# A change to a kernel

A Trainium2 kernel in raw Bass. Each change is traced through the code before it is run; then its result is given, and at the end why.

## The inputs

From the reference program:

~~~python
D_MODEL = 1024
BATCH = 1
SEQ = 256
DEPTH = 2
EPS = 1e-6
D_FF = -(-8 * D_MODEL // (3 * 256)) * 256
POOL_WINDOWS = (2, 4, 8, 16)
POOL_WIDTH = D_MODEL // 2
POOL_GROUP = POOL_WIDTH // len(POOL_WINDOWS)
HGRN_HEADS = 4
HGRN_DK = 128
HGRN_DV = (D_MODEL // 2) // HGRN_HEADS
HGRN_CHUNK = 64
HGRN_KW = HGRN_HEADS * HGRN_DK
HGRN_VW = HGRN_HEADS * HGRN_DV
HYB_IN = POOL_WIDTH + 2 * HGRN_KW + 2 * HGRN_VW
HYB_OUT = POOL_WIDTH + HGRN_VW
DIL_GROUPS = ((128, 1), (512, 4), (2048, 16))
ATT_HEADS_PER_GROUP = 8
ATT_HEAD_DIM = 64
ATT_GROUP_WIDTH = ATT_HEADS_PER_GROUP * ATT_HEAD_DIM
N_ATT_HEADS = len(DIL_GROUPS) * ATT_HEADS_PER_GROUP
ATT_QKV = 3 * len(DIL_GROUPS) * ATT_GROUP_WIDTH
ATT_OUT = ATT_GROUP_WIDTH
REL_BUCKETS = 32
REL_MAX_DIST = 2048
N_HYB = (DEPTH + 1) // 2
N_ATT = DEPTH // 2
HEAD_DIM = 128
BLOCK = 128
GRID_W = 64
NEG_INF = -1e30
RET_HEADS = D_MODEL // 256
RET_DK = 128
RET_DV = 256
RET_CHUNK = 128
RET_THETA = 10000.0
SWA_KV_HEADS = 2
def setup_inputs(seed=0):
    out = dict(first_inputs(seed))
    for name, value in second_inputs(seed + 1).items():
        if name != "x":
            out[name + "_2"] = value
    return out
def setup_inputs(seed=0):
    import zlib
    import numpy as np
    out = dict(_drawn_inputs(seed))
    spreads = {}
    factors = {'ret_norm_2': 4.264,
     'swa_q_norm_2': 8.0,
     'swa_k_norm_2': 8.0,
     'swa_sink_2': 8.0,
     'ax_q_norm_2': 8.0,
     'ax_k_norm_2': 8.0}
    for name, (base, spread) in spreads.items():
        noise = np.random.default_rng([zlib.crc32(name.encode()), seed]).standard_normal(out[name].shape)
        drawn = base * np.exp(spread * noise) if base else spread * noise
        out[name] = __import__('jax').numpy.asarray(drawn.astype(out[name].dtype))
    for name, factor in factors.items():
        out[name] = (out[name] * factor).astype(out[name].dtype)
    return out
~~~

## The kernel

This version passes the check below. Parts that the changes do not touch are left out, as marked.

~~~python
from contextlib import ExitStack
import concourse.bass as bass
from concourse import mybir
F32 = mybir.dt.float32
F32R = mybir.dt.float32r
ALU = mybir.AluOpType
ACT = mybir.ActivationFunctionType
AX = mybir.AxisListType.X
P = 128
S = 256
D = 1024
KD = D // P
# ... lines 13 to 27 left out
PHASES = [("hyb_in", 10), ("hyb_out", 4), ("ffn0", 3 * NG1), ("qkv", 18), ("att_out", 2), ("ffn1", 3 * NG1),
          ("even_in", 18), ("even_out", 8), ("mlp0", 2 * NG2), ("odd_in", 6), ("odd_out", 4), ("mlp1", 2 * NG2)]
FIRST, _n = {}, 0
# ... lines 31 to 37 left out
    FIRST[_name] = _n
# ... lines 39 to 41 left out
BLOCK0 = {"hyb_in": 0, "qkv": 5, "even_in": 14, "odd_in": 23}
# ... lines 43 to 56 left out
band_in lb_step lb_act pool_d pool_dc pool_y pool_yc
# ... lines 58 to 66 left out
def program(nc, t):
    with ExitStack() as ctx:
# ... lines 69 to 92 left out
        with ExitStack() as first:
            ada_ring = sb(first, "ada_ring", [P, 4, D])
            acc_a = sb(first, "acc_a", [P, D])
# ... lines 96 to 112 left out
            with ExitStack() as r:
                f1 = sb(r, "f1", [P, 12, S])
                tok1 = sb(r, "tok1", [P, 2, 1024])
                bandqk = sb(r, "bandqk", [P, 2048])
# ... lines 117 to 121 left out
                pooled = sb(r, "pooled", [P, 4, S])
# ... lines 123 to 161 left out
        def flat(bank, n=2):
            return ps[:, bank:bank + n, :].rearrange("p a b -> p (a b)")
# ... lines 164 to 230 left out
        def dl_tile1(hd):
            return flat(3 + 3 * hd)[:, 0:768]
        def dl_tile0(hd):
            return ps[:, 5, P:512] if hd else flat(3, 3)[:, 768:1152]
# ... lines 235 to 242 left out
        def hgrn_level(lv):
            m = 2 ** lv // 2
            bufs = [(bandqk[:, 0:1024], bandqk[:, 1024:2048]),
                    (pooled[:, :, :].rearrange("p a b -> p (a b)"), sq1[:, :, :].rearrange("p a b -> p (a b)"))]
# ... lines 247 to 253 left out
        def hgrn_factors(lv):
            if lv % 2 or lv == 0:
                return bandqk[:, 0:1024], bandqk[:, 1024:2048]
            return pooled[:, :, :].rearrange("p a b -> p (a b)"), sq1[:, :, :].rearrange("p a b -> p (a b)")
# ... lines 258 to 274 left out
        def _(sp):
# ... lines 276 to 336 left out
            proj(FIRST["hyb_in"] + 4, t["hyb_w_in"][0], HYB[2:])
# ... lines 338 to 430 left out
        def _(act):
            A = nc.scalar
            def split(H, it=0):
                if isinstance(it, int) and H >= HALVES:
                    return
                n, h = H // 2, H % 2
                if h == 0:
                    act.wait_ge(raw_in[slot(n)], in_count(n) + 16 * it)
                if H >= 4:
                    act.wait_ge(s["pe_used"], H - 3 + 12 * it)
                A.copy(whi[:, H % 4, :], raw[:, slot(n), h * HALF:(h + 1) * HALF]).then_inc(s["hi_ready"], 1)
            def evac(b, done, kind, dst, f, tok, it=0, per=0):
                act.wait_ge(s["pe_used"], done + 12 * it)
                pair = pair_of(b)
                if kind == "B":
                    out = f[:, bass.ds(dst + per * it, 4), :].rearrange("p a (i t) -> p a i t", i=2)
                    A.copy(out, unpaired(flat(pair), 4)).then_inc(s["proj_free"], 1)
                elif kind == "A":
                    A.copy(tok[:, :, dst:dst + 512].rearrange("p a (i t) -> p a i t", i=2),
                           unpaired(flat(pair), 2)).then_inc(s["proj_free"], 1)
                else:
                    A.copy(f[:, dst[0]:dst[0] + 2, :].rearrange("p a (i t) -> p a i t", i=2),
                           unpaired(ps[:, pair, :], 2))
                    A.copy(tok[:, :, dst[1]:dst[1] + 256].rearrange("p a (i t) -> p a i t", i=2),
# ... lines 455 to 526 left out
            def pre(j):
                if j < 4:
                    act.wait_ge(s["mod_ready"], KD + j)
                for k in range(KD):
                    if j < 4 and k % 2:
                        act.wait_ge(s["h32_ready"], 4 * (j - 1) + k // 2 + 1)
                        A.copy(hhi[:, k, :], h32_slot(j, k)).then_inc(s["hhi_ready"], 1)
# ... lines 534 to 547 left out
            def swiglu(n, call):
                H0, G = 2 * n, NG1 * call
                def body(g, it=0, before=range(2), after=range(2, 6)):
# ... lines 551 to 560 left out
                    A.copy(hidhi1[:, g % 2, :], hid1[:, g % 2, :]).then_inc(s["hhid_hi"], 1)
# ... lines 562 to 574 left out
            def swiglu_summed(n):
# ... lines 576 to 579 left out
                def high(g, it=0):
# ... lines 581 to 583 left out
                    A.copy(hidhi1[:, g % 2, :], hid1[:, g % 2, :]).then_inc(s["hhid_hi"], 1)
# ... lines 585 to 614 left out
                def body(g, it=0, splits=range(4)):
                    early = isinstance(it, int) and g < 3
                    act.wait_ge(s["msum"], G + g + 1 + 3 * it)
                    A.activation(tmp2[:, g % 3, :], tmp2[:, g % 3, :], ACT.Relu).then_inc(s["mrelu"], 1)
                    act.wait_ge(s["mrelu"], G + g + 1 + 3 * it)
                    if not early:
                        act.wait_ge(s["pe_used"], H0 + 4 * g - 6 + 12 * it)
                    A.activation(hid2[:, g % 3, :], tmp2[:, g % 3, :], ACT.Square).then_inc(s["mhid"], 1)
                    A.activation(hidhi2[:, g % 3, :], tmp2[:, g % 3, :], ACT.Square).then_inc(s["mhid_hi"], 1)
                    for q in splits:
                        split(H0 + 6 + 4 * g + q, it)
                for q in range(2):
                    split(H0 + 4 + q)
                for g in range(3):
                    body(g)
                with act.Fori(1, iters) as i:
                    for g in range(3):
                        body(g, i)
                for g in range(3 * iters, NG2):
                    body(g, 0, SPLITS.get(g, range(4)))
            act.dma_start(cols[:, :], t["cols"]).then_inc(s["cols_in"], 16)
            act.dma_start(vtab[:, :], t["vtab"]).then_inc(s["const_in"], 16)
            act.wait_ge(s["cols_in"], 16)
            A.activation(sc[:, :], col("c", 0, 8), ACT.Silu).then_inc(s["sil_c"], 1)
            tables(LN_EXP)
            act.wait_ge(s["one_ready"], 1)
            act.wait_ge(s["x_in"], 16)
            for tt in range(2):
                r = small[:, 5, 3 + tt:4 + tt]
                A.activation(xn1[:, tt, :], x[:, tt, :], ACT.Square, accum_out=stat[:, 4 + tt:5 + tt]) \
                    .then_inc(s["ssq_x"], 2)
                act.wait_ge(s["ssq_x"], 2 * tt + 2)
                rsqrt(r, stat[:, 4 + tt:5 + tt], 1.0 / D, s["act_step"], tt + 1, s["root_x"])
            small_n[0] += 2
            act.wait_ge(s["root_x"], 2)
            A.activation(xn1[:, 1, :], x[:, 1, :], ACT.Copy, scale=small[:, 5, 4:5]).then_inc(s["diag_ready"], 1)
            def table_row(g):
                act.wait_ge(s["vec_dil"], 3 + g)
                A.activation(vrow[:, g * VLEN_DIL:(g + 1) * VLEN_DIL], ps[0:8, 4 + g % 2, 0:VLEN_DIL], ACT.Copy,
                             scale=1.0 / DIL_SCALE).then_inc(s["vec_dil_c"], 1)
            for k in range(KD):
                split(k)
                if k == 5:
                    table_row(0)
                    table_row(1)
                if k == 7:
                    act.dma_start(bandqk[:, :], t["band"]).then_inc(s["band_in"], 16)
                    act.dma_start(poolw[:, :, :], t["pool_w"][0].rearrange("g c d -> c g d")).then_inc(s["band_in"], 16)
                if k == 0:
                    act.wait_ge(s["turned"], KD)
                act.wait_ge(s["mod_ready"], k + 1)
                if k >= 4:
                    act.wait_ge(s["hlo_ready"], k - 3)
                A.activation(h32_slot(0, k), turned_ps(0, k), ACT.Identity, bias=shcol[:, 0, k:k + 1],
                             scale=scol[:, 0, k:k + 1])
                A.activation(hhi[:, k, :], turned_ps(0, k), ACT.Identity, bias=shcol[:, 0, k:k + 1],
                             scale=scol[:, 0, k:k + 1]).then_inc(s["hhi_ready"], 1)
                if k == 6:
                    table_row(2)
                    act.wait_ge(s["vec_dil"], 3 + DG)
                    A.copy(vrow[:, 3 * VLEN_DIL:], ps[0:8, 5, :]).then_inc(s["vec_dil_c"], 1)
                    act.wait_ge(s["vec_dil_c"], 4)
                    act.dma_start(t["vec_dil"].rearrange("g h n -> h g n"),
                                  vrow[:, 0:3 * VLEN_DIL].rearrange("h (g n) -> h g n", g=3)).then_inc(s["vec_out"], 16)
                    act.dma_start(t["vec_swa"], vrow[:, 3 * VLEN_DIL:]).then_inc(s["vec_out"], 16)
            act.wait_ge(s["lb_step"], 1)
            A.activation(stat[:, 12:16], stat[:, 8:12], ACT.Exp).then_inc(s["lb_act"], 1)
            fl = f1[:, :, :].rearrange("p a b -> p (a b)")
            split(8)
            split(9)
            evac(0, KD, "A", HYB[0][2], f1, tok1)
            act.dma_start(masks[:, :, :], t["masks"]).then_inc(s["cols_in"], 16)
            evac(1, KD, "B", HYB[1][2], f1, tok1)
            split(10)
            split(11)
            act.wait_ge(s["vec_out"], 32)
            act.wait_ge(s["proj_free"], 2)
            A.activation(sq1[:, :, :].rearrange("p a b -> p (a b)"), fl[:, 1024:2048], ACT.Sigmoid,
                         scale=-1.0).then_inc(s["sig_ready"], 1)
            split(12)
# ... lines 695 to 703 stand in the diff
                a = h * S
                A.activation(bandqk[:, 1024 + a:1024 + a + S], sq1[:, h, :], ACT.Copy, scale=small[:, 4, 4 + h:5 + h])
# ... lines 706 to 715 stand in the diff
                A.activation(y1[:, g, :], ps[:, 6 + g // 2, (g % 2) * S:(g % 2 + 1) * S], ACT.Copy,
                             scale=col("pool_scale", g)).then_inc(s["pool_yc"], 1)
            def level_copies(lv):
                (q4, k4), (qn, kn), _ = hgrn_level(lv)
                act.wait_ge(s["hg_prep"], 2)
                if lv > 1:
                    act.wait_ge(s["hg_scores"], lv)
                    act.wait_ge(s["hg_step"], lv - 1)
                    act.wait_ge(s["hg_copied"], lv - 1)
                A.copy(qn[:, :, 0, :], q4[:, :, 0, :])
                A.copy(kn[:, :, 1, :], k4[:, :, 1, :]).then_inc(s["hg_copied"], 1)
            def merge_blocks(lv):
                m = 2 ** lv // 2
                act.wait_ge(s["hg_scores"], lv + 1)
                act.wait_ge(s["hg_masked"], 5)
                scores = ps[:, hgrn_bank(lv), :].rearrange("p (a b) -> p a b", a=8)
                for i in range(P // (2 * m)):
                    r, c = slice(2 * m * i, 2 * m * i + m), slice(2 * m * i + m, 2 * m * (i + 1))
                    ins = A.copy(att1[r, :, c], scores[r, :, m * i:m * (i + 1)])
                ins.then_inc(s["hg_merged"], 1)
            for i in range(8):
                if i:
                    level_copies(i)
                if i - 1 >= 5:
                    merge_blocks(i - 1)
                if i == 4:
                    evac(3, 2 * FIRST["hyb_in"] + 16, "A", 512, f1, tok1)
                if i < 7:
                    split(2 * FIRST["hyb_in"] + 16 + i)
            evac(4, 2 * FIRST["hyb_in"] + 20, "B", 8, f1, tok1)
            act.wait_ge(s["pool_yc"], 4)
            A.copy(hhi[:, 0:4, :].rearrange("p a b -> p (a b)"),
                   y1[:, 0:4, :].rearrange("p a b -> p (a b)")).then_inc(s["hyb_hi"], 1)
            merge_blocks(7)
            act.wait_ge(s["hg_scores"], NM + 1)
            A.copy(att1o[:, :, :].rearrange("p a b -> p (a b)"), ps[:, 2, :]).then_inc(s["hg_merged"], 1)
            act.wait_ge(s["proj_free"], 5)
            A.activation(fl[:, 2048:3072], fl[:, 2048:3072], ACT.Silu).then_inc(s["sig_ready"], 1)
            tables(LN_EXP)
            split(2 * FIRST["hyb_in"] + 23)
            for c in range(2):
                act.wait_ge(s["hg_o"], c + 1)
                A.activation(sq1[:, 2 * c:2 * c + 2, :].rearrange("p a b -> p (a b)"), ps[:, c, :], ACT.Square) \
                    .then_inc(s["hg_sq"], 1)
            split(2 * FIRST["hyb_out"] + 4)
            for c in range(2):
                act.wait_ge(s["hg_ssq"], c + 1)
                rsqrt(pooled[:, 2 * c:2 * c + 2, :].rearrange("p a b -> p (a b)"), ps[:, 2 + c, :], 1.0 / P,
                      s["hg_ln"], c + 1, s["hg_r"])
            split(2 * FIRST["hyb_out"] + 5)
            for c in range(2):
                act.wait_ge(s["hg_fin"], c + 1)
                A.copy(hhi[:, 4 + 2 * c:6 + 2 * c, :].rearrange("p a b -> p (a b)"),
                       y1[:, 4 + 2 * c:6 + 2 * c, :].rearrange("p a b -> p (a b)")).then_inc(s["hyb_hi"], 1)
            for q in range(2, 6):
                split(2 * FIRST["hyb_out"] + 4 + q)
            norms(1)
            pre(1)
            swiglu(FIRST["ffn0"], 0)
            norms(2)
            pre(2)
            with act.Fori(0, 2) as i:
                proj("qkv", QKV_B, f2, tok2, 0, i, 12)
            proj("qkv", QKV_A[0:2], f2, tok2, 6)
            def dl_exp(p, hd, tt):
                a, n, k = (0, 768, 4 * p + 2 * hd) if tt else (768, 384, 4 * p + 2 * hd + 1)
                act.wait_ge(s["dl_z"], k + 1)
                A.activation(prob2[:, p % 2, hd, a:a + n], prob2[:, p % 2, hd, a:a + n], ACT.Exp, scale=-1.0,
                             bias=small[:, 0, k:k + 1], accum_out=small[:, 1, k:k + 1]).then_inc(s["dl_e"], 1)
            def dl_copy(p, i):
                j0, j1 = dl_unit(i)
                act.wait_ge(s["dl_t"], 5 * p + i + 1)
                A.copy(pt2[:, j0 * P:j1 * P], dl_turned(p, i)).then_inc(s["dl_tc"], 1)
            def dl_hi(p):
                act.wait_ge(s["dl_y"], p + 1)
                A.copy(hhi[:, p, :], yd).then_inc(s["dl_yhi"], 1)
            HV = 2 * FIRST["qkv"] + 32
            split(HV + 4)
            split(HV + 5)
            dl_exp(0, 0, 1)
# ... lines 796 to 838 left out
            def sw_khi(i):
                act.wait_ge(s["nr_done"], i + 1)
                A.copy(qkhi[:, i, :], f3l[:, SWA_CHUNKS[i]:SWA_CHUNKS[i] + 512]).then_inc(s["qkv_hi"], 1)
# ... lines 842 to 849 left out
            def sw_copy(h):
# ... lines 851 to 853 left out
                A.copy(pt3[:, h % 2, :], ps[:, 2, :]).then_inc(s["sw_tc"], 1)
            def sw_yhi(i):
                act.wait_ge(s["sw_o"], 2 * i + 2)
                A.copy(yhi3[:, 2 * i:2 * i + 2, :].rearrange("p a b -> p (a b)"), ps[:, 3, :]).then_inc(s["sw_hi"], 1)
# ... lines 858 to 870 left out
            def ret_hi(h):
                act.wait_ge(s["rt_g"], h + 1)
                A.copy(hhi[:, 2 * h:2 * h + 2, :].rearrange("p a b -> p (a b)"),
# ... lines 874 to 1008 left out
            def ax_hi(i):
                act.wait_ge(s["ax_roped"], i + 1)
                A.copy(qkhi[:, i, :], f3l[:, AX_CHUNKS[i]:AX_CHUNKS[i] + 512]).then_inc(s["ax_khi"], 1)
# ... lines 1012 to 1019 left out
            def ax_copy(h):
# ... lines 1021 to 1023 left out
                A.copy(pt4[:, h % 2, :], ps[:, 2, :]).then_inc(s["ax_tc"], 1)
            def ax_yhi(i):
                act.wait_ge(s["ax_o"], 2 * i + 2)
                A.copy(y3[i], ps[:, 3, :]).then_inc(s["ax_hi"], 1)
# ... lines 1028 to 1030 left out
            A.copy(f3[:, 8:10, :].rearrange("p a (i t) -> p a i t", i=2), unpaired(ps[:, 4, :], 2)) \
# ... lines 1032 to 1060 left out
            A.copy(tok3[:, :, 0:256].rearrange("p a (i t) -> p a i t", i=2), unpaired(ps[:, 7, :], 2)) \
# ... lines 1062 to 1097 left out
        def _(dve):
# ... lines 1099 to 1104 left out
            def split(H, it=0):
                if isinstance(it, int) and H >= HALVES:
                    return
                n, h = H // 2, H % 2
                dve.wait_ge(s["hi_ready"], H + 1 + 12 * it)
                V.tensor_tensor(wlo[:, H % 4, :], raw[:, slot(n), h * HALF:(h + 1) * HALF],
                                whi[:, H % 4, :].bitcast(F32), ALU.subtract).then_inc(s["lo_ready"], 1)
# ... lines 1112 to 1114 left out
            def gate_items(j, acc, ks):
                for k in ks:
                    l = GATE_ITEMS[j] + k
                    row = ada_landed(l)
                    if k == 0 and j < 2:
                        dve.wait_ge(s[f"wrow_in{j}"], 16)
                        ins = V.scalar_tensor_tensor(out=acc[:, :], in0=row, scalar=sc[:, k:k + 1], in1=gg[:, j, :],
                                                     op0=ALU.mult, op1=ALU.add)
                    elif k == 0:
                        ins = V.tensor_scalar(acc[:, :], row, sc[:, k:k + 1], None, ALU.mult)
                    else:
                        dve.wait_ge(s["ada_step"], l)
                        ins = V.scalar_tensor_tensor(out=acc[:, :], in0=row, scalar=sc[:, k:k + 1], in1=acc[:, :],
                                                     op0=ALU.mult, op1=ALU.add)
                    ins.then_inc(s["ada_step"], 1)
# ... lines 1130 to 1153 left out
            def gate_add(j, bank):
                dve.wait_ge(s["gates_sum"], j + 1)
                dve.wait_ge(s[f"wrow_in{j % 2}"], 16 * (j // 2 + 1))
                V.tensor_tensor(gg[:, j % 2, :], flat(bank), gg[:, j % 2, :], ALU.add).then_inc(s["gate_added"], 1)
# ... lines 1158 to 1164 left out
            def whole_gate(j, bank):
                dve.wait_ge(s["gates_sum"], j + 1)
                dve.wait_ge(s["grow_in"], 16 * (j + 1))
                V.tensor_tensor(gg[:, j, :], flat(bank), grow[:, :], ALU.mult).then_inc(s["gates_ready"], 1)
# ... lines 1169 to 1293 left out
            def swiglu(n, call, modulations=False):
                H0, G = 2 * n, NG1 * call
                def items(g, a, b):
# ... lines 1297 to 1299 left out
                    if g < 2:
                        gate_items(1, acc_b, r)
                    elif g < 6:
                        col_items(2, [8 * (g // 2 - 1) + k for k in r])
                    else:
                        gate_items(2, acc_a, r)
# ... lines 1306 to 1360 left out
                    low(g + 1, it)
                    split(H0 + 13 + 6 * g, it)
                split(H0 + 4)
                split(H0 + 5)
                gate_sum(0)
                split(H0 + 6)
                value_sum(0)
                split(H0 + 7)
                product(0)
                low(0)
                with dve.Fori(0, (NG1 - 1) // 2 - 1) as i:
                    body(0, i)
                    body(1, i)
                body(NG1 - 3)
                body(NG1 - 2)
                for q in range(2):
                    split(H0 + 6 * NG1 + q)
            def mlp(n, call, iters):
                H0, G = 2 * n, NG2 * call
                def up_sum(g, it=0):
                    dve.wait_ge(s["pe_used"], H0 + 2 if isinstance(it, int) and g == 0 else H0 + 4 * g + 12 * it)
                    V.tensor_reduce(in_order(tmp2[:, g % 3, :], 2), parts_of(UP_BANK[g % 3]), AX, ALU.add) \
                        .then_inc(s["msum"], 1)
                def body(g, it=0, splits=range(4)):
                    dve.wait_ge(s["mhid_hi"], G + g + 1 + 3 * it)
                    V.tensor_tensor(hidlo2[:, g % 3, :], hid2[:, g % 3, :], hidhi2[:, g % 3, :].bitcast(F32),
                                    ALU.subtract).then_inc(s["mhid_lo"], 1)
                    if isinstance(it, int) and g == NG2 - 2:
                        up_sum(g + 1, it)
                        for q in splits:
                            split(H0 + 6 + 4 * g + q, it)
                        return
                    for q in splits[:2]:
                        split(H0 + 6 + 4 * g + q, it)
                    if not isinstance(it, int) or g < NG2 - 1:
                        up_sum(g + 1, it)
                    for q in splits[2:]:
                        split(H0 + 6 + 4 * g + q, it)
                split(H0 + 4)
                up_sum(0)
                split(H0 + 5)
                with dve.Fori(0, iters) as i:
                    for g in range(3):
                        body(g, i)
                for g in range(3 * iters, NG2):
                    body(g, 0, SPLITS.get(g, range(4)))
            V.memset(ones[:, :], 1.0)
            V.memset(shcol[:, :, :], 0.0)
            V.memset(small[:, 5, :], EPS).then_inc(s["one_ready"], 1)
            dve.wait_ge(s["sil_c"], 1)
            dve.wait_ge(s["ident_in"], 16)
            spread = h321[:, :, :].rearrange("p a b -> p (a b)").rearrange("p (k n) -> p k n", k=KD)
            link(V.tensor_tensor(spread, bcast(ident[:, :], KD), sc[:, :].unsqueeze(2).to_broadcast([P, KD, P]),
                                 ALU.mult))
            dve.wait_ge(s["one_ready"], 1)
            V.tensor_copy(scol[:, 4:8, :].rearrange("p a b -> p (a b)"), col("g_two", 0, 32))
            link(V.tensor_scalar(col("ax_q"), col("ax_q"), HEAD_SCALE, None, ALU.mult))
            link(V.tensor_scalar(col("swa_q"), col("swa_q"), HEAD_SCALE, None, ALU.mult))
            link(V.tensor_scalar(col("b_scale", 0, 32), col("b_scale", 0, 32), 1.0, None, ALU.add))
            V.tensor_tensor(stat[:, 8:12], col("lb", 0, 4), col("lb", 0, 4), ALU.subtract).then_inc(s["lb_step"], 1)
            for nh in range(2):
                dve.wait_ge(s["vec_dil"], nh + 1)
                ins = V.tensor_copy(scrow[:, nh * 512:(nh + 1) * 512], ps[:, 6 + nh, :])
            ins.then_inc(s["dve_step"], 1)
            steps[0] += 1
            scaled_x(0)
            dve.wait_ge(s["dve_step"], steps[0])
            for k in range(KD):
                first_chunk(k)
                split(k)
                first_low(k)
            lbt = small[:, 4, :]
            dve.wait_ge(s["lb_act"], 1)
            link(V.reciprocal(lbt[:, 0:4], stat[:, 12:16]))
            link(V.tensor_tensor(lbt[:, 4:8], stat[:, 12:16], lbt[:, 0:4], ALU.mult))
            link(V.tensor_tensor(lbt[:, 0:4], lbt[:, 4:8], lbt[:, 4:8], ALU.subtract))
            link(V.tensor_scalar(lbt[:, 0:4], lbt[:, 0:4], 0.0, None, ALU.max))
            V.tensor_scalar(lbt[:, 4:8], lbt[:, 0:4], -1.0, 1.0, ALU.mult, ALU.add).then_inc(s["lb_done"], 1)
            QG = bandqk[:, 0:1024]
            fl = f1[:, :, :].rearrange("p a b -> p (a b)")
# ... lines 1441 to 1454 stand in the diff
                if lv:
                    dve.wait_ge(s["hg_masked"], lv)
                else:
                    dve.wait_ge(s["att_zero"], 1)
                    dve.wait_ge(s["cols_in"], 32)
                if lv == 0:
                    ins = V.copy_predicated(att1[:, :, :], bcast(masks[:, 0, :].bitcast(mybir.dt.uint32), 8),
                                            flat(hgrn_bank(0)).rearrange("p (a b) -> p a b", a=8))
                else:
                    m = 2 ** lv // 2
                    out = att1[:, :, :].rearrange("p a (b two m) -> p a b two m", two=2, m=m)[:, :, :, 1, :]
                    mask = later(masks[:, lv, :], lv).bitcast(mybir.dt.uint32)
                    ins = V.copy_predicated(out, mask.unsqueeze(1).to_broadcast([P, 8, 64 // m, m]),
                                            ps[:, hgrn_bank(lv), :].rearrange("p (a b m) -> p a b m", a=8, m=m))
                ins.then_inc(s["hg_masked"], 1)
            def level(lv):
                (q4, k4), (qn, kn), nb = hgrn_level(lv)
                m = 2 ** lv // 2
                if lv == 1:
                    dve.wait_ge(s["hg_prep"], 2)
                    dve.wait_ge(s["pool_y"], 1)
                else:
                    dve.wait_ge(s["hg_scores"], lv)
                    dve.wait_ge(s["hg_copied"], lv - 1)
                    dve.wait_ge(s["hg_step"], lv - 1)
                t3 = tot[0][:, 0:2 * nb].rearrange("p (b two) -> p b two", two=2)
                V.tensor_tensor(qn[:, :, 1, :], q4[:, :, 1, :], t3[:, :, 0:1].to_broadcast([P, nb, m]), ALU.mult)
                V.tensor_tensor(kn[:, :, 0, :], k4[:, :, 0, :], t3[:, :, 1:2].to_broadcast([P, nb, m]), ALU.mult)
                V.tensor_tensor(tot[1][:, 0:nb], t3[:, :, 0], t3[:, :, 1], ALU.mult).then_inc(s["hg_step"], 1)
                tot.reverse()
            for i in range(8):
                if i:
# ... lines 1487 to 1494 stand in the diff
                    col_items(1, (i - 4,))
                if i == 7:
# ... lines 1497 to 1502 stand in the diff
            split(2 * FIRST["hyb_out"] + 4)
            col_items(1, (7, 8))
            dve.wait_ge(s["sig_ready"], 4)
            for c in range(2):
                yv = y1[:, 4 + 2 * c:6 + 2 * c, :].rearrange("p a b -> p (a b)")
                dve.wait_ge(s["hg_r"], c + 1)
                link(V.scalar_tensor_tensor(out=yv, in0=ps[:, c, :], scalar=col("hgrn_norm"),
                                            in1=pooled[:, 2 * c:2 * c + 2, :].rearrange("p a b -> p (a b)"),
                                            op0=ALU.mult, op1=ALU.mult))
                V.tensor_tensor(yv, yv, fl[:, 2048 + 512 * c:2560 + 512 * c], ALU.mult).then_inc(s["hg_fin"], 1)
            for c in range(2):
                dve.wait_ge(s["hyb_hi"], c + 2)
                V.tensor_tensor(hlo[:, 4 + 2 * c:6 + 2 * c, :], y1[:, 4 + 2 * c:6 + 2 * c, :],
                                hhi[:, 4 + 2 * c:6 + 2 * c, :].bitcast(F32), ALU.subtract).then_inc(s["hyb_lo"], 1)
            split(2 * FIRST["hyb_out"] + 5)
            col_items(1, (9, 10))
            split(2 * FIRST["hyb_out"] + 6)
            col_items(1, (11,))
            split(2 * FIRST["hyb_out"] + 7)
            col_items(1, (12, 13))
            whole_gate(0, 2)
            col_items(1, (14, 15))
            split(2 * FIRST["hyb_out"] + 8)
            renew(1)
            split(2 * FIRST["hyb_out"] + 9)
            pre(1)
            swiglu(FIRST["ffn0"], 0, True)
            renew(2)
            pre(2)
            mod_gate(2, 2)
            for b in range(8):
                for q in range(4):
                    split(2 * (FIRST["qkv"] + 2 * b) + 4 + q)
                    if b < 4:
                        col_items(3, (4 * b + q,))
                    elif b < 6:
                        gate_items(3, acc_a, (4 * b + q - 16,))
            def dl_scores(p, hd):
                h = 2 * p + hd
                dve.wait_ge(DL_BIAS[hd], 16 * (p + 1))
                dve.wait_ge(s["dl_s"], p + 1)
                if p >= 2:
                    dve.wait_ge(s["dl_t"], 5 * (p - 2) + (5 if hd else 3))
                for tt, a, n in ((1, 0, 768), (0, 768, 384)):
                    k, w = 2 * h + 1 - tt, n // DG
                    src = (dl_tile1(hd) if tt else dl_tile0(hd)).rearrange("p (g s) -> p g s", g=DG)
                    out = prob2[:, p % 2, hd, a:a + n]
                    win = dbias[:, hd, :, w - 1:w]
                    win = bass.AP(win.tensor, win.offset, [list(win.ap[0]), list(win.ap[1]), [-1, w]])
                    V.tensor_tensor_reduce(out=out.rearrange("p (g s) -> p g s", g=DG), in0=src, in1=win,
                                           scale=-DIL_SCALE, scalar=3.0e38, op0=ALU.add, op1=ALU.min,
                                           accum_out=small[:, 0, k:k + 1]).then_inc(s["dl_z"], 1)
            def dl_copy(p, i):
                j0, j1 = dl_unit(i)
                dve.wait_ge(s["dl_t"], 5 * p + i + 1)
                V.tensor_copy(pt2[:, j0 * P:j1 * P], dl_turned(p, i)).then_inc(s["dl_td"], 1)
            def dl_rcp(p):
                dve.wait_ge(s["dl_e"], 4 * p + 4)
                V.reciprocal(small[:, 2, 4 * p:4 * p + 4], small[:, 1, 4 * p:4 * p + 4]).then_inc(s["dl_r"], 1)
            def dl_norm(p):
                dve.wait_ge(s["dl_o"], p + 1)
                V.tensor_tensor(yd, ps[:, 2, 0:S], pt2[:, 18 * P:20 * P], ALU.mult).then_inc(s["dl_y"], 1)
            def dl_lo(p):
                dve.wait_ge(s["dl_yhi"], p + 1)
                V.tensor_tensor(hlo[:, p, :], yd, hhi[:, p, :].bitcast(F32), ALU.subtract).then_inc(s["dl_ylo"], 1)
            HV = 2 * FIRST["qkv"] + 32
            gate_add(3, 3)
            split(HV + 4)
            split(HV + 5)
            dl_scores(0, 0)
            dl_scores(0, 1)
            split(HV + 6)
            split(HV + 7)
            for p in range(4):
                if p:
                    dl_norm(p - 1)
                dl_copy(p, 1)
                dl_rcp(p)
                if p:
                    dl_lo(p - 1)
# ... lines 1583 to 1899 left out
        def _(pe):
# ... lines 1901 to 2166 left out
            m.then_inc(s["pool_d"], 1)
# ... lines 2168 to 2194 left out
            for i in range(8):
# ... lines 2196 to 2198 left out
                proj_half(HYB[b][0], 2 * (b % 3), 2 * FIRST["hyb_in"] + 12 + i, i % 4)
                if i == 0:
                    pe.wait_ge(s["pool_dc"], 1)
                    for g in range(4):
                        m = mm(ps[:, 6 + g // 2, (g % 2) * S:(g % 2 + 1) * S], poolw[:, g, :], pooled[:, g, :])
# ... lines 2204 to 2234 left out
            sum_gates(acc_a, 0, 2)
# ... lines 2236 to 2240 left out
            sum_gates(acc_a, 0, 2)
# ... lines 2242 to 2247 left out
            sum_gates(acc_a, 0, 3)
# ... lines 2249 to 2726 left out
~~~

## The check

Each version is built for the chip and then run in the instruction-level simulator with its race detector on. The run must end, and the outputs must be finite and agree with the reference within bounds. A version can fail by a data race, a semaphore race, a deadlock, NaN or inf, wrong values, a read of memory that it has not written, or a refusal by the build. The simulator fills memory that was never written with NaN and refuses most reads of bytes that still belong to an earlier tile.

## Change 1, to the kernel above

~~~diff
--- before.py
+++ after.py
@@ -695,9 +695,6 @@
             act.wait_ge(s["sig_ready"], 1)
             A.activation(fl[:, 1024:2048], fl[:, 1024:2048], ACT.Sigmoid).then_inc(s["sig_ready"], 1)
             tables(SILU)
-            split(13)
-            act.wait_ge(s["pool_d"], 1)
-            A.copy(pooled[:, :, :].rearrange("p a b -> p (a b)"), flat(6)).then_inc(s["pool_dc"], 1)
             act.wait_ge(s["lb_done"], 1)
             act.wait_ge(s["sig_ready"], 2)
             for h in range(HL):
@@ -706,10 +703,13 @@
                 ins = A.activation(fl[:, 1024 + a:1024 + a + S], fl[:, 1024 + a:1024 + a + S], ACT.Identity,
                                    bias=small[:, 4, h:h + 1], scale=small[:, 4, 4 + h:5 + h])
             ins.then_inc(s["hg_prep"], 1)
-            split(14)
             evac(2, 2 * FIRST["hyb_in"] + 12, HYB[2][0], HYB[2][2], f1, tok1)
             act.wait_ge(s["proj_free"], 3)
             A.activation(fl[:, 0:1024], fl[:, 0:1024], ACT.Silu).then_inc(s["sig_ready"], 1)
+            act.wait_ge(s["pool_d"], 1)
+            A.copy(pooled[:, :, :].rearrange("p a b -> p (a b)"), flat(6)).then_inc(s["pool_dc"], 1)
+            split(13)
+            split(14)
             split(15)
             act.wait_ge(s["pool_y"], 1)
             for g in range(4):
@@ -1441,14 +1441,17 @@
             split(8)
             split(9)
             split(10)
-            for k in range(4):
-                gate_items(0, acc_a, (k,))
-                split(11 + k)
+            gate_items(0, acc_a, (0,))
+            split(11)
+            gate_items(0, acc_a, (1,))
+            split(12)
+            gate_items(0, acc_a, (2, 3))
             dve.wait_ge(s["hg_prep"], 1)
             dve.wait_ge(s["sig_ready"], 3)
             V.tensor_tensor(QG, fl[:, 0:1024], fl[:, 1024:2048], ALU.mult).then_inc(s["hg_prep"], 1)
             gate_items(0, acc_a, (4,))
-            split(15)
+            split(13)
+            split(14)
             tot = [fl[:, 1024:2048], tot2[:, :]]
             def merge(lv):
                 dve.wait_ge(s["hg_scores"], lv + 1)
@@ -1487,8 +1490,8 @@
                     level(i)
                 if 0 <= i - 1 < 5:
                     merge(i - 1)
-                if i < 7:
-                    split(2 * FIRST["hyb_in"] + 16 + i)
+                if i:
+                    split(2 * FIRST["hyb_in"] + 14 + i)
                 if 1 <= i <= 3:
                     gate_items(0, acc_a, (i + 4,))
                 elif 4 <= i <= 6:
@@ -1497,6 +1500,7 @@
                     dve.wait_ge(s["hyb_hi"], 1)
                     V.tensor_tensor(hlo[:, 0:4, :], y1[:, 0:4, :], hhi[:, 0:4, :].bitcast(F32), ALU.subtract) \
                         .then_inc(s["hyb_lo"], 1)
+            split(2 * FIRST["hyb_in"] + 22)
             col_items(1, (3, 4))
             split(2 * FIRST["hyb_in"] + 23)
             col_items(1, (5, 6))
~~~

### Trace

1. The diff, hunk by hunk.
- Act hunk 1: `split(13)`, the wait on `pool_d` and the copy of banks 6-7 into `pooled` (increments `pool_dc`) leave their place before the head loop.
- Act hunk 2: `split(14)` leaves its place before `evac(2, ...)`. After the Silu of `fl[:, 0:1024]` come the `pool_d` wait, the copy, `split(13)`, `split(14)`, then the old `split(15)`.
- DVE hunk 1: the loop over `gate_items(0, acc_a, (k,))` and `split(11 + k)` is unrolled. Splits 13 and 14 move after the `QG` product and gate item 4, and `split(15)` leaves.
- DVE hunk 2: the loop's split becomes `split(14 + i)` for i = 1..7, covering 15..21.
- DVE hunk 3: `split(22)` is added after the loop.

2. Which halves are split, and in which order? `hyb_in` is the first phase with ten chunks, so twenty halves, and `evac(0, KD)`, `evac(2, ...+12)`, `evac(3, ...+16)`, `evac(4, ...+20)` fit `FIRST["hyb_in"] = 0`. Act issues 12, then 13, 14, 15, then 16..22 in its loop, then 23. DVE issues 11, 12, 13, 14, then i = 1: 15, i = 2: 16, i = 7: 21, then 22, 23. Each half occurs once, in order, on both engines, so the counts `H + 1` of `hi_ready` and `lo_ready` still mean the same half.

3. Does `evac(2, 12, ...)` now stand before a split it needs? It waits for `pe_used` 12, meaning halves 0..11. Act has issued splits up to 12 by then, and DVE has `split(11)` and `split(12)` before its `hg_prep` wait. No circle there.

4. Does PE's first trip circle? `proj_half(..., 12 + i, ...)` at i = 0 needs half 12, which both engines issue early. Then `pe.wait_ge(s["pool_dc"], 1)` needs the Act copy, which needs `pool_d`, incremented on PE before that loop. Act reaches the copy after `evac(2)` and the Silu. Half 13 on Act waits `pe_used` 10, and on DVE follows `QG`, which needs `sig_ready` 3, incremented by the Silu before the copy. These all advance.

5. The level loop. At DVE i = 1, `level(1)` needs `hg_prep` 2 and `pool_y` 1; `merge(0)` needs `hg_scores` 1; then `split(15)`. If score level n is produced in PE trip n, as the pairing of loops suggests (those lines are left out), DVE at i = 4 needs `hg_scores` 4, so PE through trip 3 and half 15, which was split at i = 1. In general trip k needs half 11 + k, and halves through 13 + k are already split. Act at i waits `pe_used` 13 + i for `split(16 + i)`, half 12 + i. At the last trip DVE waits `hyb_hi` 1; Act's path to it needs `pe_used` 20, half 19, split on DVE at i = 5. No deadlock shows in the printed lines.

6. The loads behind the splits. Gate item 4 now precedes DVE splits 13 and 14, so `ada_landed` must come true without those splits freeing a `raw` slot. The issuing code for both rings is left out, so this stays open.

7. `pooled` and banks 6-7. PE writes the pool output into banks 6-7 only after `pool_dc`, and the first other writers of `pooled` in the level buffers, `level(1)` and `level_copies(1)`, follow `pool_y`, which follows that matmul. The later copy is ordered on both sides.

8. Which waits did the removed block also carry? `bandqk` is loaded by `act.dma_start(bandqk[:, :], t["band"])`, all 2048 columns, the pooling band. Its reader is the pooling matmul whose last instruction carries `m.then_inc(s["pool_d"], 1)`. The head loop then overwrites the same buffer: `A.activation(bandqk[:, 1024 + a:1024 + a + S], sq1[:, h, :], ...)`, a = 0, 256, 512, 768, so columns 1024..2047. Before the change `act.wait_ge(s["pool_d"], 1)` stood in front of this loop. Now it stands after it.

9. Does another wait cover that write? In front of the loop Act has `vec_out` 32, `proj_free` 2, `sig_ready` 1 and 2 (Act's own), `lb_done` 1 (DVE's lower-bound chain, which reads no pool result), and `split(12)`, which waits `pe_used` 9. Only the last concerns PE at this point. It proves half 8 used, and therefore covers the pooling matmul only if PE issues that matmul before half 8 completes. The pooling matmul reads tokens that `evac(0, KD, "A", ...)` puts into `tok1` after `pe_used` 8. PE's place for halves 8..11 relative to the pool is in the omitted lines, so this is not certain. If the matmul follows any half of block 2 beyond 8, nothing orders its `bandqk` reads with Act's write.

10. The second half of the buffer. DVE writes `QG = bandqk[:, 0:1024]` after `hg_prep` 1 and `sig_ready` 3. Formerly `hg_prep` 1 carried the `pool_d` wait with it. Now both increments precede Act's `pool_d` wait. What they carry is `pe_used` 12 through `evac(2)`, half 11. The Trainium skill's TensorE page states that matmuls start and complete in program order, so this covers the pool only if it was issued before half 11. With the pool after block 2, which keeps PE from idling while `tok1` is evacuated, both writes are unordered.

11. What the order suggests. PE prints `pool_d` at line 2166 and the loop from half 12 at 2195, so the pool comes before half 12, likely during or after block 2's work. The old code put `split(13)`, needing `pe_used` 10, before the `pool_d` wait, which agrees with `pool_d` coming later than half 9. The skill's overview page states that engines synchronise only through semaphores, and that unsynchronised access to the same memory is a hazard.

12. Weighing. Split order, semaphore counts and the loop waits hold in the printed lines. The likeliest fault is that Act's head loop, and then DVE's `QG`, overwrite the band in `bandqk` while PE's pooling matmuls may still read it. The detector would name it a write after an unordered read; wrong pooled values are possible but second. A load-ring deadlock (step 6) ranks below. The version passes only if the hidden PE code issues the pool before half 8. Forecast: a data race on `bandqk`.

Verdict before the run: it fails with a data race (chance of passing: 30 in 100).

### Result

The version failed with a data race.

~~~text
RaceCondition: Single-core race (core 0)
WRITE(bandqk) without proper synchronization with prior op READ(bandqk) which is PE instruction #239, but this WRITE is only synchronized with PE instructions through #213.
Prior Instruction I-5204 :  PE Matmult out=[dt.float32@ps_set+3072:[[4096, 128], [1, 256]]] in=[dt.float32@bandqk_set+1024:[[2048, 128], [1, 256]], dt.float32@tok1_set+1024:[[2048, 128], [1, 128]]] start_tensor_calc=False stop_tensor_calc=True tile_size=(128, 128) tile_position=(0, 0) 
Current Instruction I-912 : ACT Activation wait:S[sig_ready]>=2 out=[dt.float32@bandqk_set+1024:[[2048, 128], [1, 256]]] in=[dt.float32@sq1_set:[[1024, 128], [1, 256]], 0, dt.float32@small_set+68:[[96, 128], [1, 1]], 0] func=ActivationFunctionType.Copy 
~~~

## Trying a fix

Step 8 found it. The ACT write I-912 at `bandqk_set+1024` is the head loop's Copy, synchronised with PE only through #213; the pooling read I-5204 is PE #239. The `pool_d` wait belongs before that loop, whence `hg_prep` carries it to DVE.

~~~diff
--- before.py
+++ after.py
@@ -696,4 +696,5 @@
             A.activation(fl[:, 1024:2048], fl[:, 1024:2048], ACT.Sigmoid).then_inc(s["sig_ready"], 1)
             tables(SILU)
+            act.wait_ge(s["pool_d"], 1)
             act.wait_ge(s["lb_done"], 1)
             act.wait_ge(s["sig_ready"], 2)
~~~

The wait orders both the head loop's writes and, through `hg_prep` 1, the `QG` write after the pooling matmuls. It should not deadlock: halves through 12 are split without it, and the old `pool_d` wait also preceded `evac(2, ...)`. The later wait on 1 stays harmless. The remaining risk is the load order behind gate item 4, now ahead of DVE splits 13 and 14. That risk is real but the smaller part. Chance of passing: 77 in 100.

The patched version passed the check.

The run confirms that the restored `pool_d` wait closes the race and that the load order behind gate item 4 does not hang; the patched version was not run on a chip. It cures the fault. It gives up the overlap of Act's head loop with the pool, but keeps the later copy and splits. The second `pool_d` wait is now redundant. `QG`, never reported, was not tested alone.

## Why change 1 failed

The message reports the unordered write, and the rule is on the Trainium skill's overview page: engines synchronise only through semaphores, and unsynchronised access to the same memory is a real hazard. Before the change, the same `pool_d` wait ahead of the head loop protected both halves of `bandqk`. A chip could therefore pool with overwritten band values (not run).

The trace in hindsight. The forecast before the first run was right, and by the right cause: step 8 found the lost wait and step 9 weighed its cover.

Steps 9 to 11 rested on left-out PE lines; step 11's placing of the pool was a guess. Step 11 also misnumbers a line: lines 1901 to 2166 are left out, so the `pool_d` increment is line 2167. The message's two PE numbers settle step 9's doubt. Step 6's load order was open; the patched version keeps that order and ran to the end. No `QG` race was reported; in the patched version `hg_prep` 1 follows the `pool_d` wait.

To carry over. When a block containing a wait is moved later on a queue, list every read and write that the wait now follows rather than precedes, also on engines that wait for increments made in between, and check each against the last conflicting access on another engine; here the wait guarded `bandqk` as well as the copy beside it.
